# A change to a kernel

A Trainium2 kernel in raw Bass. Each change is traced through the code before it is run; then its result is given, and at the end why.

## The inputs

From the reference program:

~~~python
D_MODEL = 2048
BATCH = 1
SEQ = 256
DEPTH = 2
PLE_DIM = 256
D_FF = 4 * D_MODEL
EPS = 1e-6
NEG = -1e30
FORCE_BONUS = 1e6
LRU_WIDTH = D_MODEL // 2
LRU_HEADS = 16
LRU_HEAD_DIM = LRU_WIDTH // LRU_HEADS
CONV_WIDTH = 4
LRU_C = 8.0
POOL_WIDTH = D_MODEL // 2
POOL_WINDOWS = (2, 4, 8, 16)
POOL_GROUPS = len(POOL_WINDOWS)
POOL_GROUP_DIM = POOL_WIDTH // POOL_GROUPS
AB_IN = 2 * LRU_WIDTH + POOL_WIDTH
AB_MIX = LRU_WIDTH + POOL_WIDTH
N_HEADS = 16
HEAD_DIM = D_MODEL // N_HEADS
N_KV = 4
HPG = N_HEADS // N_KV
KV_WIDTH = N_KV * HEAD_DIM
CMP_LEN = 32
CMP_STRIDE = 16
CMP_HIDDEN = 512
SEL_LEN = 64
SEL_TOPN = 16
WINDOW = 512
N_BRANCH = 3
Q_BLOCK = 32
C_MIX = N_HEADS * HEAD_DIM
C_IN = C_MIX + 6 * KV_WIDTH + N_BRANCH * N_HEADS
N_EVEN = (DEPTH + 1) // 2
N_ODD = DEPTH // 2
HEAD_DIM_2 = 128
N_HEADS_2 = D_MODEL // HEAD_DIM_2
A_Q_HEADS = N_HEADS_2 // 2
A_KV_HEADS = A_Q_HEADS // 4
A_HALF_WINDOW = 128
B_HEADS = N_HEADS_2 - A_Q_HEADS
C_HEADS = N_HEADS_2
GRID_W = 64
def setup_inputs(seed=0):
    out = dict(first_inputs(seed))
    for name, value in second_inputs(seed + 1).items():
        if name != "x":
            out[name + "_2"] = value
    return out
def setup_inputs(seed=0):
    import zlib
    import numpy as np
    out = dict(_drawn_inputs(seed))
    spreads = {}
    factors = {'ab_conv_b': 3.252,
     'ab_b_rgate': 8.0,
     'ab_b_igate': 6.57,
     'c_cmp_pos_k': 8.0,
     'c_cmp_pos_v': 8.0,
     'ln_ple_g': 7.008,
     'ln_ab_2': 7.061,
     'sink_a_2': 8.0,
     'ln_c_2': 8.0,
     'rpb_c_2': 6.201,
     'ln_f_2': 2.854}
    for name, (base, spread) in spreads.items():
        noise = np.random.default_rng([zlib.crc32(name.encode()), seed]).standard_normal(out[name].shape)
        drawn = base * np.exp(spread * noise) if base else spread * noise
        out[name] = __import__('jax').numpy.asarray(drawn.astype(out[name].dtype))
    for name, factor in factors.items():
        out[name] = (out[name] * factor).astype(out[name].dtype)
    return out
~~~

## The kernel

This version passes the check below. Parts that the changes do not touch are left out, as marked.

~~~python
from contextlib import ExitStack
import numpy as np
import concourse.bass as bass
from concourse import mybir
ALU = mybir.AluOpType
ACT = mybir.ActivationFunctionType
AX_X = mybir.AxisListType.X
F32 = mybir.dt.float32
F32R = mybir.dt.float32r
P = 128
S = 256
TOK = S // P
D = 2048
KT = D // P
NW = 512
GT = 4
NCH = D // NW
HD = 128
NH = 16
# ... lines 20 to 23 left out
LT = LRU // P
PADC = 3
PADP = 16
NCMP = 15
NKV = 4
# ... lines 29 to 38 left out
CHUNK0 = {}
NC = 0
for _name, _n in ORDER:
    CHUNK0[_name] = NC
# ... lines 43 to 58 left out
def build(nc, A, out):
# ... lines 60 to 67 left out
    def sem(name):
        return ctx.enter_context(nc.semaphore(name))
# ... lines 70 to 73 left out
    ident = sb("ident", [P, P])
# ... lines 75 to 78 left out
    sinks = sb("sinks", [P, 8])
    bias_c = sb("bias_c", [P, NH, TOK, NCMP])
    valid_c = sb("valid_c", [P, TOK, NCMP])
    mask3 = sb("mask3", [P, S])
    kcmpT = sb("kcmpT", [P, NKV * NCMP])
    vcmp = sb("vcmp", [NCMP, NKV, HD])
    xc, rg, ig, th, _, xr, uT, pool_w = overlay(
# ... lines 86 to 89 left out
    z1, cT, chid, chidT, cw2, posT, blk = overlay(
# ... lines 91 to 93 left out
    _, gw_hi, gw = overlay(
        ("z1_", [P, TOK * W_C + 2 * NKV * S]), ("gw_hi", [P, GW], F32R), ("gw", [P, GW]))
    _, _, gw_lo = overlay(
# ... lines 97 to 108 left out
    stq, stk, stv, qkT, prob, prT, bias = overlay(
        ("stq", [P, TOK, 4, HD]), ("stk", [P, TOK, 4, HD]), ("stv", [NCMP, 4, HD]), ("qkT", [P, 2, 2 * S]),
        ("prob", [P, 2, TOK, S + 2]), ("prT", [P, 2, TOK, S]), ("bias", [P, 4, TOK, S]))
# ... lines 112 to 114 left out
    vecs = sb("vecs", [P, 9, LT])
    soft = sb("soft", [P, 4, LT])
    invcnt = sb("invcnt", [P, 4, PADP])
# ... lines 118 to 123 left out
    group_used = sem("group_used")
# ... lines 125 to 129 left out
    tlo_done = sem("tlo_done")
    kept = sem("kept")
    h_done = sem("h_done")
    hid_done = sem("hid_done")
    gp_done = sem("gp_done")
    sq_done = sem("sq_done")
    ms_done = sem("ms_done")
    root_done = sem("root_done")
# ... lines 138 to 143 stand in the diff
    dve_chain = sem("dve_chain")
    soft_exp = sem("soft_exp")
    m_tp = sem("m_tp")
    m_ev = sem("m_ev")
    gated = sem("gated")
    conv_step = sem("conv_step")
    conv_done = sem("conv_done")
# ... lines 151 to 165 left out
    cmp_in = sem("cmp_in")
    c_tp = sem("c_tp")
    c_ev = sem("c_ev")
    gw_hi_done = sem("gw_hi_done")
    gw_lo_done = sem("gw_lo_done")
# ... lines 171 to 179 left out
    cmp_ev = sem("cmp_ev")
    bias_in = [sem(f"bias_in{i}") for i in range(4)]
    bias_ok = sem("bias_ok")
    staged = [sem(f"staged{i}") for i in range(4)]
    staged_v = [sem(f"staged_v{i}") for i in range(4)]
    qk_tp = sem("qk_tp")
# ... lines 186 to 188 left out
    max_done = sem("max_done")
# ... lines 190 to 197 left out
    pv_mm = sem("pv_mm")
# ... lines 199 to 204 left out
    def split_act(act, C, n):
        act.wait_ge(landed[n % RAW], (C * 2 + n // RAW + 1) * 16)
        if not isinstance(C, int) or C * GT + n >= RING:
            act.wait_ge(group_used, C * GT + (n - RING + 1))
        act.activation(w_hi[:, n % RING], raw[:, n % RAW], ACT.Copy).then_inc(hi_done, 1)
    def split_dve(dve, C, n):
        dve.wait_ge(hi_done, C * GT + (n + 1))
        dve.tensor_tensor(w_lo[:, n % RING], raw[:, n % RAW], w_hi[:, n % RING].bitcast(F32),
                          ALU.subtract).then_inc(split_done, 1)
    def pe_group(pe, C, A0, n, lhs, tiles=None, then=None, width=NW, turn=None):
        hi, lo = lhs
        pe.wait_ge(split_done, C * GT + (n + 1))
        for t in range(TOK):
            if n == 0 and not (isinstance(A0, int) and A0 == 0):
                pe.wait_ge(acc_free[t], A0)
            for i in range(GT):
                kt = GT * n + i
                if tiles is not None and t == 0:
                    pe.wait_ge(tlo_done, tiles + (kt + 1))
# ... lines 224 to 233 left out
        mm.then_inc(group_used, 1)
    def pe_chunk(pe, C, A0, lhs, width=NW, turn=None, before=None):
# ... lines 236 to 239 left out
    def pe_tile(pe, T0, kt, src, ready):
        if ready is not None:
            ready(kt)
        pe.wait_ge(tlo_done, T0 + (kt - 1))
# ... lines 244 to 257 left out
    def pe_turn(pe, tr, c):
        def turn(i):
            if i == 0:
                tr.ready(pe, c)
            pe.wait_ge(tlo_done, c * 4 + (tr.T0 + i - 1))
# ... lines 263 to 273 left out
    def act_turn(act, tr, c):
        for i in range(GT):
            act.wait_ge(tp_done, c * 4 + (tr.T0 - KT + i + 1))
            act.activation(at_tile(tr.dst[0], c, i), tp[i % 2][:, 0:S], ACT.Copy, scale=gain_of(tr, c, i))\
                .then_inc(thi_done, 1)
    def dve_turn(dve, tr, c):
        for i in range(GT):
            dve.wait_ge(thi_done, c * 4 + (tr.T0 + i + 1))
            dve.scalar_tensor_tensor(
                out=at_tile(tr.dst[1], c, i), in0=tp[i % 2][:, 0:S], scalar=gain_of(tr, c, i),
                in1=at_tile(tr.dst[0], c, i).bitcast(F32), op0=ALU.mult, op1=ALU.subtract).then_inc(tlo_done, 1)
    def act_tiles(act, T0, hi, gain, tiles):
        for kt in tiles:
            act.wait_ge(tp_done, T0 - KT + (kt + 1))
            act.activation(hi[:, kt], tp[kt % 2][:, 0:S], ACT.Copy,
                           scale=1.0 if gain is None else gains[:, gain, kt:kt + 1]).then_inc(thi_done, 1)
    def dve_tiles(dve, T0, hi, lo, gain, tiles):
        for kt in tiles:
            dve.wait_ge(thi_done, T0 + (kt + 1))
            dve.scalar_tensor_tensor(
                out=lo[:, kt], in0=tp[kt % 2][:, 0:S], scalar=1.0 if gain is None else gains[:, gain, kt:kt + 1],
                in1=hi[:, kt].bitcast(F32), op0=ALU.mult, op1=ALU.subtract).then_inc(tlo_done, 1)
    def dve_means(dve, m, eps):
        dve.wait_ge(sq_done, TOK * (m + 1))
        dve.tensor_scalar(stat[:, 1], stat[:, 0], 1.0 / D, eps, ALU.mult, ALU.add).then_inc(ms_done, 1)
    def act_root(act, m):
        act.wait_ge(ms_done, m + 1)
        act.activation(stat[:, 2], stat[:, 1], ACT.Sqrt).then_inc(root_done, 1)
    def dve_rstd(dve, m):
        dve.wait_ge(root_done, m + 1)
        dve.reciprocal(rstd[:, :], stat[:, 2]).then_inc(rstd_done, 1)
    def act_project(act, C, A0, m, dst, func=ACT.Copy, width=NW):
        for t in range(TOK):
            if t == 0:
                act.wait_ge(acc0_done, A0 + 1)
                act.wait_ge(rstd_done, m + 1)
            else:
                act.wait_ge(group_used, C * GT + GT)
            act.activation(dst(t), acc[t][:, 0:width], func, scale=rstd[:, t:t + 1]).then_inc(acc_free[t], 1)
    def act_keep(act, A0, col):
        for t in range(TOK):
            act.wait_ge(acc_free[t], A0 + 1)
            act.activation(h[:, t, bass.ds(col, NW)], part[:, t, :], ACT.Copy).then_inc(kept, 1)
    def dve_residual(dve, C, A0, col, to_part=False):
        for t in range(TOK):
            if t == 0:
                dve.wait_ge(acc0_done, A0 + 1)
            else:
                dve.wait_ge(group_used, C * GT + GT)
            old = h[:, t, bass.ds(col, NW)]
            dve.tensor_tensor(part[:, t, :] if to_part else old, acc[t][:, :], old, ALU.add).then_inc(acc_free[t], 1)
    class Attention:
        def __init__(self, rounds, units, z, q_col, k_parts, unit0, cmp0, stage0, round0, table, gated=False,
                     silu_col=None, y_col=0, sink=False, masked=False, table0=0):
            self.rounds, self.units, self.z, self.q_col, self.k_parts = rounds, units, z, q_col, k_parts
            self.unit0, self.cmp0, self.stage0, self.round0 = unit0, cmp0, stage0, round0
            self.table, self.table0, self.gated, self.silu_col = table, table0, gated, silu_col
            self.y_col, self.sink, self.masked = y_col, sink, masked
            self.n = len(units)
            self.per_head = self.n // 4
            self.full = [u[0] == S for u in units]
            self.copies = 1 + len(k_parts(0))
        def U(self, i, u):
            return i * self.n + (self.unit0 + u)
# ... lines 338 to 343 left out
    for hh in range(4):
        ks = 2 * (hh % 2)
        units1 += [(S, hh, ks, (D + 3 * 512, HD), 1), (S, hh, ks + 1, (D + 5 * 512, HD), 2), (NCMP, hh, None, None, 0)]
    attn1 = Attention(NKV, units1, z1, 0, lambda hh: [(D + 2 * 512, HD, 2 * (hh % 2)), (D + 4 * 512, HD, 2 * (hh % 2) + 1)],
                      unit0=0, cmp0=0, stage0=0, round0=0, table=A["bias1"], gated=True)
    attn2a = Attention(2, [(S, hh, hh, (1280, HD), None) for hh in range(4)], z2, 0, lambda hh: [(1024, HD, hh)],
                       unit0=48, cmp0=16, stage0=12, round0=4, table=A["bias2"], silu_col=4608, sink=True)
    attn2b = Attention(2, [(S, hh, hh, (3584 + hh * HD, 512), None) for hh in range(4)], z2, 1536,
                       lambda hh: [(2560 + hh * HD, 512, hh)], unit0=56, cmp0=16, stage0=16, round0=6,
                       table=A["bias2"], table0=2, silu_col=5632, y_col=1024)
    attn3 = Attention(4, [(S, hh, hh, (4096 + hh * HD, 512), None) for hh in range(4)], z3, 0,
                      lambda hh: [(2048 + hh * HD, 512, hh)], unit0=64, cmp0=16, stage0=20, round0=8,
                      table=A["bias3"], silu_col=6144, masked=True)
# ... lines 357 to 385 stand in the diff
            pool.tensor_tensor(bias[:, hh], bias[:, hh], mask3[:, :].unsqueeze(1).broadcast_to([P, TOK, S]), ALU.add)\
                .then_inc(bias_ok, 1)
    def pe_qk(pe, at, i, u):
        r, hh, kk = u % 2, at.units[u][1], at.units[u][2]
        pe.wait_ge(staged[hh], at.in_slot(i))
        some(pe, qk_ev, at.U(i, u - 1))
        for t in range(TOK):
            mm = pe.transpose(tp[r][:, t * P:(t + 1) * P], stq[:, t, hh, :], ident[:, :])
        if kk is not None:
            for t in range(TOK):
                mm = pe.transpose(tp[r][:, S + t * P:S + (t + 1) * P], stk[:, t, kk, :], ident[:, :])
        mm.then_inc(qk_tp, 1)
    def pe_scores(pe, at, i, u):
        r, w = u % 2, at.units[u][0]
        pe.wait_ge(qk_ev, at.U(i, u + 1))
        some(pe, max_done, at.U(i, u - 1))
        for t in range(TOK):
            rhs = qkT[:, r, S:2 * S] if at.full[u] else kcmpT[:, bass.ds(i * NCMP, NCMP)]
            mm = pe.matmul(pa[:, r, t * S:t * S + w], qkT[:, r, t * P:(t + 1) * P], rhs, start=True, stop=True)
        mm.then_inc(s_mm, 1)
    def pe_turn_p(pe, at, i, u):
        r = u % 2
        if at.full[u]:
            pe.wait_ge(exp_done, at.U(i, u + 1))
        else:
            pe.wait_ge(pmask, at.M(i, u + 1))
        some(pe, p_ev, at.U(i, u - 1))
# ... lines 413 to 420 left out
    def pe_apply(pe, at, i, u):
        r = u % 2
        pe.wait_ge(p_ev, at.U(i, u + 1))
        some(pe, y_done, at.U(i, u - 1))
        for t in range(TOK):
            if at.full[u]:
                c0, per = at.units[u][3]
# ... lines 428 to 430 left out
            else:
                if t == 0:
                    pe.wait_ge(staged_v[at.units[u][1]], i * 16 + 16)
                mm = pe.matmul(acc[r][:, t * P:(t + 1) * P], prT[0:NCMP, r, 0, t * P:(t + 1) * P],
                               stv[:, at.units[u][1], :], start=True, stop=True)
        mm.then_inc(pv_mm, 1)
    def act_qk(act, at, i, u):
        r = u % 2
        w = 2 * S if at.full[u] else S
        act.wait_ge(qk_tp, at.U(i, u + 1))
        some(act, s_mm, at.U(i, u - 1))
        act.activation(qkT[:, r, 0:w], tp[r][:, 0:w], ACT.Copy, scale=QSCALE ** 0.5).then_inc(qk_ev, 1)
    def act_exp(act, at, i, u):
        r, w = u % 2, at.units[u][0] + (1 if at.sink else 0)
        act.wait_ge(neg_done, at.U(i, u + 1))
# ... lines 446 to 450 left out
    def act_turn_p(act, at, i, u):
        r = u % 2
        act.wait_ge(p_tp, at.U(i, u + 1))
        some(act, pv_mm, at.U(i, u - 1))
        if at.full[u]:
            act.activation(prT[:, r].rearrange("p a b -> p (a b)"), pa[:, 2 + r, :], ACT.Copy).then_inc(p_ev, 1)
        else:
            act.activation(prT[0:NCMP, r, 0, :], pa[0:NCMP, 2 + r, 0:S], ACT.Copy).then_inc(p_ev, 1)
    def dve_max(dve, at, i, u):
        w, hh, r = at.units[u][0], at.units[u][1], u % 2
        dve.wait_ge(s_mm, at.U(i, u + 1))
# ... lines 462 to 464 left out
        else:
            dve.wait_ge(bias_in[hh], i * 16 + (at.round0 + 1) * 16)
# ... lines 467 to 470 left out
        if at.full[u]:
# ... lines 472 to 475 left out
            m.then_inc(max_done, 1)
        else:
# ... lines 478 to 481 left out
            dve.tensor_reduce(small[:, 0, r], prob[:, r, :, 0:w], AX_X, ALU.max).then_inc(max_done, 1)
        dve.wait_ge(max_done, at.U(i, u + 1))
        some(dve, exp_done, at.U(i, u - 1))
        if at.sink:
            dve.tensor_scalar(small[:, 1, r], small[:, 0, r], sink, -1.0, ALU.max, ALU.mult).then_inc(neg_done, 1)
        else:
            dve.tensor_scalar(small[:, 1, r], small[:, 0, r], -1.0, None, ALU.mult).then_inc(neg_done, 1)
    def dve_factor(dve, at, i, u):
        r = u % 2
        dve.wait_ge(exp_done, at.U(i, u + 1))
# ... lines 492 to 496 left out
        if at.gated:
            gate = z1[:, :, bass.ds(i * 4 + (C_GATES + at.units[u][4] * NH + at.units[u][1]), 1)]
            dve.wait_ge(rden_done, at.U(i, u + 1))
            dve.tensor_tensor(small[:, 4, r], small[:, 3, r], gate.rearrange("p t a -> p (t a)"), ALU.mult)\
                .then_inc(coef_done, 1)
    def dve_y(dve, at, i, u):
        r, hh = u % 2, at.units[u][1]
        begins = u % at.per_head == 0
        dve.wait_ge(pv_mm, at.U(i, u + 1))
        if at.gated:
            dve.wait_ge(coef_done, at.U(i, u + 1))
            if not begins:
                dve.wait_ge(y_done, at.U(i, u))
        else:
            dve.wait_ge(rden_done, at.U(i, u + 1))
# ... lines 512 to 543 left out
    def each_round(eng, at, body):
        body(eng, at, 0)
        with eng.Fori(1, at.rounds) as i:
            body(eng, at, i)
    TILES_BEFORE = {AHEAD + 1: range(0, 8), AHEAD + 2: range(8, 12), AHEAD + 3: range(12, 16)}
    def act_splits(act, C, tr=None, c=None, tiles=None, squares=None):
# ... lines 550 to 557 left out
    def dve_splits(dve, C, tr=None, c=None, tiles=None, means=None):
# ... lines 559 to 566 left out
    def act_product(act, name, ends, tiles=None, last=False, turn=None, turn0=None, squares=None, root=None):
        C0, A0 = CHUNK0[name], ACC0[name]
        act_splits(act, C0, turn0, NCH - 1, tiles, squares)
        if root is not None:
            act_root(act, root)
        c = 0
        for count, end in ends:
            if c == 0:
                if end:
                    end(C0, A0, 0)
                c, count = 1, count - 1
            if last and c + count == dict(ORDER)[name]:
                count -= 1
            if count:
                with act.Fori(c - 1, c + count - 1) as j:
                    act_splits(act, j + (C0 + 1), turn, j)
                    if end:
                        end(j + (C0 + 1), j + (A0 + 1), j + 1)
            c += count
        if last:
            split_act(act, C0 + c, AHEAD)
            if ends[-1][1]:
                ends[-1][1](C0 + c, A0 + c, c)
# ... lines 590 to 605 left out
    def pe_product(pe, name, lhs, src=None, run=None, ready=None, x_ready=None, turn=None, turn0=None,
# ... lines 607 to 610 left out
        else:
            if x_ready:
                x_ready()
            for n in range(GT):
                if turn0 and n == GT - 1:
                    pe.wait_ge(tlo_done, turn0.T0 + KT)
# ... lines 617 to 622 left out
    def freed(eng, name, n, t=None):
        for tt in (range(TOK) if t is None else [t]):
            eng.wait_ge(acc_free[tt], ACC0[name] + n)
# ... lines 626 to 636 left out
    turn_gate = Turn("gate0", aT, 3, by_gate(0))
# ... lines 638 to 658 left out
    def pe_mlp(pe, l):
        C0, A0 = CHUNK0[f"mlp{l}"], ACC0[f"mlp{l}"]
        def quarter(j, last):
# ... lines 662 to 665 left out
            for n in range(GT):
                if n == GT - 1:
                    pe.wait_ge(tlo_done, tr.T0 + KT)
# ... lines 669 to 692 left out
    def pool_mlp(pool, l):
        A0 = ACC0[f"mlp{l}"]
        with pool.Fori(0, MLP_N) as j:
            with pool.Fori(0, NCH) as c:
                for t in range(TOK):
                    pool.wait_ge(acc_free[t], c + j * 8 + (A0 + 1))
                    pool.tensor_tensor(part[:, t, :], part[:, t, :], part[:, t, :], ALU.mult).then_inc(hid_done, 1)
# ... lines 700 to 712 left out
    def act_round_p(act, l):
        act.wait_ge(p_in, 16 * (l + 1))
        act.activation(pT_hi[:, :, :], pT[:, :, :], ACT.Copy).then_inc(p_hi, 1)
    def dve_split_p(dve, l):
        dve.wait_ge(p_hi, l + 1)
        dve.tensor_tensor(pT_lo[:, :, :], pT[:, :, :], pT_hi[:, :, :].bitcast(F32), ALU.subtract).then_inc(p_lo, 1)
    def act_proj(act, l, m):
        C0, A0 = CHUNK0[f"proj{l}"], ACC0[f"proj{l}"]
        for n in range(NCH):
# ... lines 722 to 724 left out
            if n == 2:
                act_norm(act, m, lambda: act.wait_ge(kept, 8 + 24 * l))
            if n == 3:
                act_root(act, m)
            for t in range(TOK):
                if t == 0:
                    act.wait_ge(acc0_done, A0 + n + 1)
                else:
                    act.wait_ge(group_used, C0 * GT + n + 1)
                act.activation(proj[:, t, n * NW:(n + 1) * NW], acc[t][:, :], ACT.Copy).then_inc(acc_free[t], 1)
# ... lines 735 to 741 left out
    def pe_proj(pe, l):
        C0, A0 = CHUNK0[f"proj{l}"], ACC0[f"proj{l}"]
        pe.wait_ge(p_lo, l + 1)
        for n in range(NCH):
# ... lines 746 to 754 left out
            mm.then_inc(group_used, 1)
# ... lines 756 to 758 left out
        pe.wait_ge(tlo_done, turn_out[l].T0 + KT)
    def act_gate_end(act, l, m):
        def end(C, A_, c):
# ... lines 762 to 764 left out
            if l == 0:
                for t in range(TOK):
                    act.wait_ge(h_done, c * 2 + (t + 1))
                    act.activation(h[:, t, bass.ds(c * NW, NW)], part[:, t, :], ACT.Copy).then_inc(kept, 1)
# ... lines 769 to 776 left out
    def dve_gate_end(dve, l):
        def end(C, A_, c):
            for t in range(TOK):
                dve.wait_ge(gp_done, c * 2 + (l * 8 + t + 1))
                old = h[:, t, bass.ds(c * NW, NW)]
                dve.tensor_tensor(part[:, t, :] if l == 0 else old, old, gpart[:, t, :], ALU.add).then_inc(h_done, 1)
        return end
    def residual_end(dve, to_part=False):
        return lambda C, A_, c: dve_residual(dve, C, A_, c * NW, to_part)
    def put(z, base=0):
        return lambda c: (lambda t: z[:, t, bass.ds(c * NW + base, NW)])
    def project_end(act, m, z, func=ACT.Copy):
        return lambda C, A_, c: act_project(act, C, A_, m, put(z)(c), func)
    def act_norm(act, m, wait):
        wait()
        if m > 0:
            act.wait_ge(ms_done, m)
        for t in range(TOK):
            if t > 0:
                act.wait_ge(sq_done, TOK * m + t)
            act.activation(pa[:, :, :].rearrange("p a b -> p (a b)"), h[:, t, :], ACT.Square,
                           accum_out=stat[:, 0, t:t + 1]).then_inc(sq_done, 1)
    block = ctx.enter_context(nc.Block())
    @block.sync
    def _(sp):
        for g in range(RAW):
            sp.dma_start(raw[:, g].rearrange("p a b -> p (a b)"), wstream[g]).then_inc(landed[g], 16)
        def stream(first, last):
            with sp.Fori(first, last) as i:
                for g in range(RAW):
                    sp.wait_ge(split_done, i * RAW + (g + 1 - RAW))
# ... lines 808 to 826 stand in the diff
        sp.wait_ge(out_done, 16)
        sp.wait_ge(rpb_out, 16 * RPB_DMAS)
    @block.gpsimd
# ... lines 830 to 835 stand in the diff
                               w.rearrange("(j a) i o -> a i j o", a=2)[half]).then_inc(bd_in, 16)
# ... lines 837 to 842 stand in the diff
        pool.wait_ge(pool_step, 1)
        pool.tensor_tensor(pw1[:, :, 3:N], pw0[:, 2:8, 3:N], pw0[:, 2:8, 1:N - 2], ALU.add).then_inc(pool_step, 1)
        pool.wait_ge(pool_step, 2)
        pool.tensor_tensor(pw0[:, 4:8, 7:N], pw1[:, 2:6, 7:N], pw1[:, 2:6, 3:N - 4], ALU.add).then_inc(pool_step, 1)
        pool.wait_ge(pool_step, 3)
        pool.tensor_tensor(pw1[:, 4:6, 15:N], pw0[:, 6:8, 15:N], pw0[:, 6:8, 7:N - 8], ALU.add).then_inc(pool_step, 1)
        pool.wait_ge(pool_step, 4)
        for g, s in enumerate((pw0[:, 0:2], pw1[:, 0:2], pw0[:, 4:6], pw1[:, 4:6])):
            win = 2 << g
            pool.tensor_tensor(s[:, :, PADP:2 * PADP], s[:, :, PADP:2 * PADP],
                               invcnt[:, g, :].unsqueeze(1).broadcast_to([P, 2, PADP]), ALU.mult).then_inc(pool_step, 1)
            pool.tensor_scalar(s[:, :, 2 * PADP:], s[:, :, 2 * PADP:], 1.0 / win, None, ALU.mult).then_inc(pool_step, 1)
            pool.wait_ge(pool_step, 4 + 3 * g + 2)
            pool.tensor_tensor(uT[:, 2 * g:2 * g + 2, PADP:], s[:, :, PADP:], uT[:, 2 * g:2 * g + 2, PADP:],
                               ALU.subtract).then_inc(pool_step, 1)
        pool.wait_ge(mix_lo, 6)
        pool.wait_ge(pool_mm, 8)
        pool.dma_start(pT[:, :, :], A["pT"][0].rearrange("(k p) s -> p k s", p=P)).then_inc(p_in, 16)
        b3 = A["bias3"]
        for hh in range(NH):
            for r in range(4):
                t, half = r // 2, r % 2
                src = bass.AP(tensor=A["rpb"].tensor, offset=(hh * 15 + 7 - r) * 64 * 128 + 63,
                              ap=[[127, 64], [64 * 128, 4], [1, 64]])
                dst = b3[hh // 4, half * 64:half * 64 + 64, bass.ds((hh % 4) * 512 + t * S, S)]\
                    .rearrange("p (k c) -> p k c", k=4)
                pool.dma_start(dst, src).then_inc(rpb_out, 16)
        pool_mlp(pool, 0)
        pool_gate(pool, 0)
        freed(pool, "c_in", 1)
        pool.dma_start(gw[:, :], A["gate_w"]).then_inc(cmp_in, 16)
        pool.dma_start(posT[:, :, :], A["posT"].rearrange("a d l -> d a l")).then_inc(cmp_in, 16)
        pool.wait_ge(cmp_in, 32)
        pool.memset(blk[:, CL * M:], 0.0).then_inc(blk_done, 1)
        for kv in range(2):
            pool.wait_ge(c_ev, kv * 4 + 4)
            if kv == 1:
                pool.wait_ge(gates_done, 1)
                pool.dma_start(cw2[:, 0], A["w2_k"].rearrange("(f p) d -> p f d", p=P)).then_inc(cmp_in, 16)
                pool.dma_start(cw2[:, 1], A["w2_v"].rearrange("(f p) d -> p f d", p=P)).then_inc(cmp_in, 16)
# ... lines 883 to 891 left out
        pool.wait_ge(tlo_done, TILE0["y1"] + KT)
        pool.dma_start(pT[:, :, :], A["pT"][1].rearrange("(k p) s -> p k s", p=P)).then_inc(p_in, 16)
        pool_mlp(pool, 1)
        pool_gate(pool, 1)
        pool.dma_start(gfull[:, :], A["g1"]).then_inc(g_in, 16)
        each_round(pool, attn3, pool_mask)
        pool.wait_ge(tlo_done, TILE0["c2_out"] + KT)
        pool.dma_start(gfull[:, :], A["g2"]).then_inc(g_in, 16)
    @block.scalar
    def _(act):
        act.dma_start(gains[:, :, :], A["gains"]).then_inc(gains_in, 16)
# ... lines 903 to 915 stand in the diff
            act.wait_ge(x_in[n], 16)
            for kt in range(GT * n, GT * (n + 1)):
                act.activation(aT_hi[:, kt], xT[:, kt], ACT.Copy, scale=gains[:, 0, kt:kt + 1]).then_inc(thi_done, 1)
# ... lines 919 to 931 stand in the diff
                act.wait_ge(m_tp, k + 1)
                dst = xr[:, k, PADC:] if k < LT else uT[:, k - LT, PADP:]
                act.activation(dst, tp[k % 2][:, 0:S], ACT.Copy).then_inc(m_ev, 1)
        def decays(half):
            for q in range(GT):
                j = GT * half + q
                act.wait_ge(gates_mm, j + 1)
                act.activation(rg[:, j], pa[:, q, 0:S], ACT.Sigmoid, bias=vecs[:, 5, j:j + 1])
                act.activation(ig[:, j], pa[:, q, S:2 * S], ACT.Sigmoid, bias=vecs[:, 6, j:j + 1]).then_inc(gates_sg, 1)
            act.wait_ge(gates_sg, GT * (half + 1))
            tiles = range(GT * half, GT * (half + 1))
            for j in tiles:
                e = act.activation(th[:, j], rg[:, j], ACT.Tanh, scale=soft[:, 2, j:j + 1])
            e.then_inc(tanh_done, 1)
            for j in tiles:
                e = act.activation(rg[:, j], rg[:, j], ACT.Exp, scale=soft[:, 3, j:j + 1])
            e.then_inc(decay_done, 1)
        def root(half):
            act.wait_ge(lru_dve, LRU_STEPS * half + 3)
            t = th[:, GT * half:GT * (half + 1), :]
            act.activation(t, t, ACT.Sqrt, scale=2.0).then_inc(lru_root, 1)
        def round_lru(half):
            act.wait_ge(gated, GT * (half + 1))
            act.wait_ge(group_used, CHUNK0["ab_in"] * GT + 5 * GT + 3 + half)
            act.activation(aT_hi[:, LT + GT * half:LT + GT * (half + 1), :], xc[:, GT * half:GT * (half + 1), :],
                           ACT.Copy).then_inc(mix_hi, 1)
# ... lines 958 to 964 stand in the diff
            if c in (2, 3):
                decays(c - 2)
# ... lines 967 to 974 stand in the diff
            if c == 5:
                for g in range(4):
                    act.wait_ge(pool_mm, 2 * g + 2)
                    act.wait_ge(group_used, (C0 + 5) * GT + g // 2 + 1)
                    for j in (2 * g, 2 * g + 1):
                        e = act.activation(aT_hi[:, j, :], pa[:, g, (j % 2) * S:(j % 2 + 1) * S], ACT.Copy,
                                           scale=vecs[:, 8, j:j + 1])
                    e.then_inc(mix_hi, 1)
        round_lru(0)
        C0, A0 = CHUNK0["ab_out"], ACC0["ab_out"]
# ... lines 985 to 989 left out
        act_round_p(act, 0)
        with act.Fori(0, NCH - 1) as j:
            act_splits(act, j + (C0 + 1), turn_out[0], j)
            act_keep(act, j + (A0 + 1), j * NW + NW)
        act_proj(act, 0, 1)
        act_mlp(act, 0, 1)
        def tiles_of(run, gain=None):
# ... lines 997 to 1006 stand in the diff
            act.activation(blk_hi[kv][:, a], blk[:, a], ACT.Copy).then_inc(blk_hi_done, 1)
        def hidden_end(kv):
            act.wait_ge(group_used, B + (V_GROUP, CMP_GROUPS)[kv])
            if kv == 1:
                act.wait_ge(chid_tp, 1)
            act.activation(chid[:, :], acc[kv][0:M, :], ACT.Gelu_apprx_tanh).then_inc(chid_done, 1)
        split_act(act, C, AHEAD)
# ... lines 1014 to 1017 left out
        for m in range(AHEAD + 1, CMP_GROUPS + AHEAD):
            if m == AHEAD + 2:
                act.wait_ge(gates_tp, 1)
                for t in range(TOK):
                    e = act.activation(z1[:, t, C_GATES:W_C], acc[1][:, t * P:t * P + NG], ACT.Sigmoid,
                                       scale=rstd[:, t:t + 1])
# ... lines 1024 to 1032 left out
            split_act(act, C, m)
        act_attention(act, attn1)
        def out_end(C, A_, c):
            act_keep(act, A_, c * NW)
# ... lines 1037 to 1041 left out
        act_product(act, "gate1", [(4, act_gate_end(act, 1, 5))], turn0=turn_mlp[1],
                    squares=lambda: act_norm(act, 5, lambda: act.wait_ge(kept, 40)), root=5)
        act_norm(act, 6, lambda: act.wait_ge(h_done, 16))
        act_root(act, 6)
        act_product(act, "ab2_in", [(9, project_end(act, 7, z2)), (4, project_end(act, 7, z2, ACT.Silu))],
                    tiles_of("ab2_in", 6), squares=lambda: act_norm(act, 7, lambda: act.wait_ge(fin_done, 1)), root=7)
        act_attention(act, attn2a)
        act_attention(act, attn2b)
        act_product(act, "ab2_out", [(4, None)], tiles_of("ab2_out"))
        act_product(act, "c2_in", [(12, project_end(act, 8, z3)), (4, project_end(act, 8, z3, ACT.Silu))],
                    tiles_of("c2_in", 7), squares=lambda: act_norm(act, 8, lambda: freed(act, "ab2_out", 4)), root=8)
        act_attention(act, attn3)
        act_product(act, "c2_out", [(4, None)], tiles_of("c2_out"), last=True)
        act_norm(act, 9, lambda: freed(act, "c2_out", 4))
        act_root(act, 9)
    @block.vector
    def _(dve):
        chain = [0]
        def link(ins):
            chain[0] += 1
            ins.then_inc(dve_chain, 1)
            dve.wait_ge(dve_chain, chain[0])
        lam, mag, y, sp, neg = vecs[:, 7], soft[:, 0], soft[:, 1], soft[:, 2], soft[:, 3]
        def split_x(n):
            if n == 0:
                dve.wait_ge(gains_in, 16)
            dve.wait_ge(x_in[n], 16)
            for kt in range(GT * n, GT * (n + 1)):
                dve.wait_ge(thi_done, kt + 1)
                dve.scalar_tensor_tensor(out=aT_lo[:, kt], in0=xT[:, kt], scalar=gains[:, 0, kt:kt + 1],
                                         in1=aT_hi[:, kt].bitcast(F32), op0=ALU.mult, op1=ALU.subtract)\
                    .then_inc(tlo_done, 1)
        for n in range(AHEAD):
# ... lines 1075 to 1084 stand in the diff
            link(dve.tensor_tensor(y, y, sp, ALU.mult))
            link(dve.tensor_tensor(mag, y, y, ALU.mult))
            link(dve.tensor_scalar(sp, mag, 1.0 / 19, None, ALU.mult))
            for n in range(17, 1, -2):
                link(dve.scalar_tensor_tensor(out=sp, in0=sp, scalar=1.0 / n, in1=mag, op0=ALU.add, op1=ALU.mult))
            link(dve.scalar_tensor_tensor(out=sp, in0=sp, scalar=1.0, in1=y, op0=ALU.add, op1=ALU.mult))
            link(dve.tensor_scalar(mag, lam, -1.0, 0.0, ALU.mult, ALU.max))
# ... lines 1092 to 1098 stand in the diff
            else:
                dve.wait_ge(m_ev, 2 * GT)
            tiles = range(GT * half, GT * (half + 1))
            for k in range(4):
                for q, j in enumerate(tiles):
                    if k == 0:
                        dve.tensor_scalar(xc[:, j], xr[:, j, 0:S], vecs[:, 0, j:j + 1], vecs[:, 4, j:j + 1],
                                          ALU.mult, ALU.add).then_inc(conv_step, 1)
                    else:
                        dve.wait_ge(conv_step, 12 * half + GT * (k - 1) + q + 1)
                        d = dve.scalar_tensor_tensor(out=xc[:, j], in0=xr[:, j, k:k + S], scalar=vecs[:, k, j:j + 1],
                                                     in1=xc[:, j], op0=ALU.mult, op1=ALU.add)
                        d.then_inc(*((conv_done, 4) if k == 3 else (conv_step, 1)))
        def lru_inputs(half):
# ... lines 1113 to 1121 left out
            dve.tensor_tensor(th[:, a, :], th[:, a, :], w, ALU.mult).then_inc(lru_dve, 1)
            dve.wait_ge(gates_sg, GT * (half + 1))
            dve.tensor_tensor(ig[:, a, :], ig[:, a, :], xc[:, a, :], ALU.mult).then_inc(lru_dve, 1)
        def lru(half):
# ... lines 1126 to 1129 left out
            dve.tensor_tensor(ig[:, a, :], ig[:, a, :], th[:, a, :], ALU.mult).then_inc(lru_dve, 1)
            dve.wait_ge(lru_dve, n + 5)
            dve.wait_ge(decay_done, half + 1)
            for j in range(GT * half, GT * (half + 1)):
                s = dve.tensor_tensor_scan(xc[:, j], rg[:, j], ig[:, j], 0.0, ALU.mult, ALU.add)
            s.then_inc(lru_dve, 1)
        def gate_tiles(half):
            dve.wait_ge(lru_dve, LRU_STEPS * (half + 1))
            for j in range(GT * half, GT * (half + 1)):
                dve.wait_ge(m_tp, 2 * LT + j + 1)
                dve.tensor_tensor(xc[:, j], tp[j % 2][:, 0:S], xc[:, j], ALU.mult).then_inc(gated, 1)
        def split_lru(half):
            dve.wait_ge(mix_hi, 5 + half)
            a, b = slice(GT * half, GT * (half + 1)), slice(LT + GT * half, LT + GT * (half + 1))
            dve.tensor_tensor(aT_lo[:, b, :], xc[:, a, :], aT_hi[:, b, :].bitcast(F32), ALU.subtract)\
                .then_inc(mix_lo, 1)
        C0 = CHUNK0["ab_in"]
        for c in range(6):
            split_dve(dve, C0 + c, AHEAD)
# ... lines 1149 to 1154 stand in the diff
                gate_tiles(0)
            split_dve(dve, C0 + c, AHEAD + 2)
            if c in (3, 4):
# ... lines 1158 to 1165 stand in the diff
                d = dve.scalar_tensor_tensor(out=aT_lo[:, j, :], in0=pa[:, g, (j % 2) * S:(j % 2 + 1) * S],
                                             scalar=vecs[:, 8, j:j + 1], in1=aT_hi[:, j, :].bitcast(F32),
                                             op0=ALU.mult, op1=ALU.subtract)
            d.then_inc(mix_lo, 1)
        split_lru(0)
        C0, A0 = CHUNK0["ab_out"], ACC0["ab_out"]
        for n in range(AHEAD, AHEAD + GT):
# ... lines 1173 to 1178 left out
        with dve.Fori(0, NCH - 1) as j:
# ... lines 1180 to 1185 left out
        dve_product(dve, "gate0", dve_gate_end(dve, 0), turn=turn_gate, turn0=turn_mlp[0], norm=(2, 1e-6))
        def kv_tiles(half):
            for n in range(NKV * half, NKV * (half + 1)):
                dve.wait_ge(c_tp, n + 1)
                dve.tensor_copy(cT[:, half, n % NKV, :], tp[n % 2][:, 0:S]).then_inc(c_ev, 1)
        dve_product(dve, "c_in", None, turn0=turn_gate, norm=(3, 1e-6), stop=8)
        for half in range(2):
            for n in range(AHEAD, AHEAD + GT):
# ... lines 1194 to 1201 stand in the diff
            dve.tensor_tensor(blk_lo[kv][:, a], blk[:, a], blk_hi[kv][:, a].bitcast(F32), ALU.subtract)\
                .then_inc(blk_lo_done, 1)
        def hidden_tiles(kv):
            dve.wait_ge(chid_tp, kv + 1)
            if kv == 1:
                dve.wait_ge(cmp_mm, 1)
            dve.tensor_copy(chidT[:, 0:HID // P * M], tp[0][:, 0:HID // P * M]).then_inc(chid_ev, 1)
        def compressed(kv):
            dve.wait_ge(cmp_mm, kv + 1)
            if kv == 0:
                dve.tensor_scalar(kcmpT[:, :], tp[1][:, 0:M], QSCALE ** 0.5, None, ALU.mult).then_inc(cmp_ev, 1)
            else:
                dve.tensor_copy(vcmp[:, :, :], tp[1][0:NCMP, :].rearrange("n (g d) -> n g d", g=NKV)).then_inc(cmp_ev, 1)
        C = CHUNK0["cmp_k"]
        split_dve(dve, C, AHEAD)
# ... lines 1217 to 1220 left out
        for m in range(AHEAD + 1, CMP_GROUPS + AHEAD):
# ... lines 1222 to 1227 left out
            split_dve(dve, C, m)
# ... lines 1229 to 1251 left out
        dve_product(dve, "ab2_in", None, tiles_of("ab2_in", 6), norm=(7, 1e-5))
# ... lines 1253 to 1255 left out
        dve_product(dve, "c2_in", None, tiles_of("c2_in", 7), norm=(8, 1e-5))
# ... lines 1257 to 1260 left out
    def _(pe):
        def mixer_turn(c):
            def turn(i):
# ... lines 1264 to 1268 left out
                elif k >= 18:
                    pe.wait_ge(gated, k - 17)
# ... lines 1271 to 1294 left out
        def before_group(c):
            def before(n):
                if c == 0:
                    pe.wait_ge(tlo_done, GT * (n + 1))
# ... lines 1299 to 1327 left out
        for half in range(2):
            pe_chunk(pe, CHUNK0["c_in"] + 8 + half, ACC0["c_in"] + 8 + half, aT, turn=kv_turn(half))
        B = CHUNK0["cmp_k"] * GT
        pe.wait_ge(gw_lo_done, 1)
# ... lines 1332 to 1342 left out
        def hidden_turn(kv):
            pe.wait_ge(chid_done, kv + 1)
            if kv == 0:
                pe.wait_ge(c_ev, 8)
                pe.wait_ge(cmp_in, 64)
            else:
                pe.wait_ge(cmp_ev, 1)
# ... lines 1350 to 1363 left out
        for m in range(CMP_GROUPS):
# ... lines 1365 to 1383 left out
            mm.then_inc(group_used, 1)
        hidden_turn(1)
        second_product(1)
        pe.wait_ge(cmp_ev, 2)
        pe_attention(pe, attn1)
        pe_product(pe, "c_out", aT, z1, "y1", once(lambda: pe.wait_ge(y_done, attn2a.unit0)), turn=turn_out[1])
        pe_proj(pe, 1)
        pe_mlp(pe, 1)
        pe_product(pe, "gate1", bT, turn0=turn_mlp[1])
        pe_product(pe, "ab2_in", aT, h, "ab2_in", once(lambda: pe.wait_ge(fin_done, 1)))
        pe_attention(pe, attn2a)
        pe_attention(pe, attn2b)
        pe_product(pe, "ab2_out", aT, z2, "ab2_out", once(lambda: pe.wait_ge(y_done, attn3.unit0)))
        pe_product(pe, "c2_in", aT, h, "c2_in", after_residual(pe, "ab2_out"))
# ... lines 1398 to 1404 stand in the diff
GW = KT * NG + 20
BW = M + 8
BLK = CL * M + 8
BLK_PARTS = slice(0, 8 * M + 8), slice(8 * M + 8, BLK)
V_GROUP, CMP_GROUPS = 8, 16
def _stream(w, rows=None):
    k, n = w.shape
# ... lines 1412 to 1415 left out
def _layout(a):
# ... lines 1417 to 1432 left out
    c_in = a["c_w_in"][0]
# ... lines 1434 to 1467 left out
    def table(b):
# ... lines 1469 to 1484 left out
    o["mask3"] = np.tile(np.where(inside, 0.0, neg), (2, 4)).astype(f)
# ... lines 1486 to 1488 left out
def kernel(**inputs):
# ... lines 1490 to 1493 left out
    A = {k: nc.dram_tensor(f"in_{k}", v.shape, mybir.dt.from_np(v.dtype), kind="ExternalInput").ap()
         for k, v in arrays.items()}
    A["bias3"] = nc.dram_tensor("bias3", (4, P, 4 * TOK * S), F32, kind="Internal").ap()
# ... lines 1497 to 1500 left out
~~~

## The check

Each version is built for the chip and then run in the instruction-level simulator with its race detector on. The run must end, and the outputs must be finite and agree with the reference within bounds. A version can fail by a data race, a semaphore race, a deadlock, NaN or inf, wrong values, a read of memory that it has not written, or a refusal by the build. The simulator fills memory that was never written with NaN and refuses most reads of bytes that still belong to an earlier tile.

## Change 1, to the kernel above

~~~diff
--- before.py
+++ after.py
@@ -138,6 +138,7 @@
     rstd_done = sem("rstd_done")
     x_in = [sem(f"x_in{n}") for n in range(GT)]
     gains_in = sem("gains_in")
+    x_row_in = sem("x_row_in")
     const_in = sem("const_in")
     bd_zero = sem("bd_zero")
     bd_in = sem("bd_in")
@@ -357,29 +358,28 @@
     def some(eng, s, value, least=1):
         if not isinstance(value, int) or value >= least:
             eng.wait_ge(s, value)
+    def stage_qk(sp, at, i, hh):
+        last_use = at.U(i, (hh + 1) * at.per_head - at.n)
+        some(sp, qk_tp, last_use if not at.gated else at.U(i, (hh + 3) * at.per_head - at.n) if hh < 2
+             else at.U(i, (hh - 1) * at.per_head))
+        sp.dma_start(stq[:, :, hh, :], at.z[:, :, bass.ds(i * 512 + (at.q_col + hh * HD), HD)])\
+            .then_inc(staged[hh], 16)
+        for col, per, slot in at.k_parts(hh):
+            sp.dma_start(stk[:, :, slot, :], at.z[:, :, bass.ds(i * per + col, HD)]).then_inc(staged[hh], 16)
+    def stage_v(sp, at, i, hh):
+        some(sp, pv_mm, at.U(i, (hh + 1) * at.per_head - at.n))
+        sp.dma_start(stv[:, hh, :], vcmp[:, bass.ds(i, 1), :].rearrange("n a d -> n (a d)")).then_inc(staged_v[hh], 16)
+    def stage_bias(sp, at, i, hh):
+        some(sp, max_done, at.U(i, (hh + 1) * at.per_head - at.n))
+        sp.dma_start(bias[:, hh].rearrange("p t k -> p (t k)"),
+                     at.table[bass.ds(i + at.table0, 1), :, hh * 512:(hh + 1) * 512].rearrange("a p n -> (a p) n"))\
+            .then_inc(bias_in[hh], 16)
     def sp_round(sp, at, i):
-        peeled = at.gated and isinstance(i, int)
-        def stage_v(hh):
-            sp.dma_start(stv[:, hh, :], vcmp[:, bass.ds(i, 1), :].rearrange("n a d -> n (a d)")).then_inc(staged_v[hh], 16)
         for hh in range(4):
-            last_use = at.U(i, (hh + 1) * at.per_head - at.n)
-            some(sp, qk_tp, last_use if not at.gated else at.U(i, (hh + 3) * at.per_head - at.n) if hh < 2
-                 else at.U(i, (hh - 1) * at.per_head))
-            sp.dma_start(stq[:, :, hh, :], at.z[:, :, bass.ds(i * 512 + (at.q_col + hh * HD), HD)])\
-                .then_inc(staged[hh], 16)
-            for col, per, slot in at.k_parts(hh):
-                sp.dma_start(stk[:, :, slot, :], at.z[:, :, bass.ds(i * per + col, HD)]).then_inc(staged[hh], 16)
-            if at.gated and not peeled:
-                some(sp, pv_mm, last_use)
-                stage_v(hh)
-            some(sp, max_done, last_use)
-            sp.dma_start(bias[:, hh].rearrange("p t k -> p (t k)"),
-                         at.table[bass.ds(i + at.table0, 1), :, hh * 512:(hh + 1) * 512].rearrange("a p n -> (a p) n"))\
-                .then_inc(bias_in[hh], 16)
-        if peeled:
-            sp.wait_ge(cmp_ev, 2)
-            for hh in range(4):
-                stage_v(hh)
+            stage_qk(sp, at, i, hh)
+            if at.gated:
+                stage_v(sp, at, i, hh)
+            stage_bias(sp, at, i, hh)
     def pool_mask(pool, at, i):
         for hh in range(4):
             pool.wait_ge(bias_in[hh], i * 16 + (at.round0 + 1) * 16)
@@ -808,19 +808,38 @@
                     sp.dma_start(raw[:, g].rearrange("p a b -> p (a b)"),
                                  wstream[bass.ds(i * RAW + g, 1)].rearrange("g p n -> (g p) n"))\
                         .then_inc(landed[g], 16)
+        def heads(stage, at):
+            for hh in range(4):
+                stage(sp, at, 0, hh)
+        def more_rounds(at, first=1):
+            with sp.Fori(first, at.rounds) as i:
+                sp_round(sp, at, i)
         at1, at2, at3 = (CHUNK0[x] * GT // RAW + 2 for x in ("c_out", "ab2_out", "c2_out"))
-        stream(1, at1)
+        stream(1, at1 - 1)
         freed(sp, "gates", 1)
         sp.wait_ge(group_used, CHUNK0["cmp_k"] * GT + CMP_GROUPS)
-        each_round(sp, attn1, sp_round)
+        heads(stage_qk, attn1)
+        heads(stage_bias, attn1)
+        stream(at1 - 1, at1)
+        sp.wait_ge(cmp_ev, 2)
+        heads(stage_v, attn1)
+        more_rounds(attn1)
         stream(at1, at2)
+        freed(sp, "ab2_in", 12)
+        sp.wait_ge(group_used, (CHUNK0["ab2_in"] + 12) * GT + 2)
+        heads(stage_qk, attn2a)
         freed(sp, "ab2_in", 13)
-        each_round(sp, attn2a, sp_round)
-        each_round(sp, attn2b, sp_round)
+        heads(stage_bias, attn2a)
+        more_rounds(attn2a)
+        more_rounds(attn2b, 0)
         stream(at2, at3)
+        freed(sp, "c2_in", 15)
+        sp.wait_ge(group_used, (CHUNK0["c2_in"] + 15) * GT + 2)
+        heads(stage_qk, attn3)
         freed(sp, "c2_in", 16)
         sp.wait_ge(rpb_out, 16 * RPB_DMAS)
-        each_round(sp, attn3, sp_round)
+        heads(stage_bias, attn3)
+        more_rounds(attn3)
         stream(at3, NC * GT // RAW)
         sp.wait_ge(fin_done, 2)
         sp.dma_start(out.rearrange("b (t p) d -> p (b t) d", p=P), h[:, :, :]).then_inc(out_done, 16)
@@ -830,6 +849,7 @@
     def _(pool):
         pool.memset(bd[:, :, :, :], 0.0).then_inc(bd_zero, 1)
         pool.wait_ge(bd_zero, 1)
+        pool.wait_ge(tlo_done, KT)
         for n, w in enumerate((A["w_r"], A["w_i"])):
             for half in range(2):
                 pool.dma_start(bd[half * 64:half * 64 + 64, n, :, half * 64:half * 64 + 64],
@@ -837,6 +857,7 @@
         pool.memset(uT[:, :, 0:PADP], 0.0).then_inc(pads_zero, 1)
         pool.wait_ge(m_ev, 2 * LT)
         pool.wait_ge(pads_zero, 1)
+        pool.wait_ge(const_in, 16 * LATE_LOADS)
         pool.wait_ge(lru_dve, 2 * LRU_STEPS)
         N = PADP + S
         pool.tensor_tensor(pw0[:, :, 1:N], uT[:, :, 1:N], uT[:, :, 0:N - 1], ALU.add).then_inc(pool_step, 1)
@@ -903,13 +924,11 @@
         for n in range(GT):
             act.dma_start(xT[:, GT * n:GT * (n + 1), :], A["xT"].rearrange("(g k p) s -> g p k s", p=P, k=GT)[n])\
                 .then_inc(x_in[n], 16)
-        loads = [(ident[:, :], A["ident"]), (h[:, :, :], A["x"].rearrange("b (t p) d -> p (b t) d", p=P)),
-                 (vecs[:, :, :], A["vecs"]), (invcnt[:, :, :], A["invcnt"]), (pool_w[:, :, :], A["pool_w"]),
-                 (sinks[:, :], A["sinks"]), (bias_c[:, :, :, :], A["bias_c"]), (valid_c[:, :, :], A["valid_c"]),
-                 (mask3[:, :], A["mask3"])]
-        assert len(loads) == LOADS
-        for dst, src in loads:
-            act.dma_start(dst, src).then_inc(const_in, 16)
+        loads = [(ident[:, :], A["ident"]), (vecs[:, :, :], A["vecs"]),
+                 (h[:, :, :], A["x"].rearrange("b (t p) d -> p (b t) d", p=P))]
+        late = [(invcnt[:, :, :], A["invcnt"]), (pool_w[:, :, :], A["pool_w"]), (sinks[:, :], A["sinks"]),
+                (bias_c[:, :, :, :], A["bias_c"]), (valid_c[:, :, :], A["valid_c"]), (mask3[:, :], A["mask3"])]
+        assert len(loads) == LOADS and len(late) == LATE_LOADS
         def round_x(n):
             if n == 0:
                 act.wait_ge(gains_in, 16)
@@ -919,13 +938,10 @@
         for n in range(AHEAD):
             round_x(n)
             split_act(act, 0, n)
+            if n == 1:
+                for dst, src in loads:
+                    act.dma_start(dst, src).then_inc(x_row_in, 16)
         round_x(AHEAD)
-        def first():
-            act.wait_ge(const_in, 16 * LOADS)
-            act_norm(act, 0, lambda: None)
-            act.wait_ge(dve_chain, 1)
-            act.activation(soft[:, 1], soft[:, 0], ACT.Exp, scale=-1.0).then_inc(soft_exp, 1)
-            act_root(act, 0)
         def mixer_tiles(c):
             for i in range(GT):
                 k = GT * c + i
@@ -958,7 +974,16 @@
         C0, A0 = CHUNK0["ab_in"], ACC0["ab_in"]
         for c in range(6):
             split_act(act, C0 + c, AHEAD)
+            if c == 0:
+                act_norm(act, 0, lambda: act.wait_ge(x_row_in, 16 * LOADS))
             split_act(act, C0 + c, AHEAD + 1)
+            if c == 0:
+                act_root(act, 0)
+            if c == 1:
+                for dst, src in late:
+                    act.dma_start(dst, src).then_inc(const_in, 16)
+                act.wait_ge(dve_chain, 1)
+                act.activation(soft[:, 1], soft[:, 0], ACT.Exp, scale=-1.0).then_inc(soft_exp, 1)
             if 1 <= c <= 4:
                 mixer_tiles(c - 1)
             split_act(act, C0 + c, AHEAD + 2)
@@ -967,8 +992,6 @@
             if c in (3, 4):
                 root(c - 3)
             split_act(act, C0 + c, AHEAD + 3)
-            if c == 0:
-                first()
             if c > 0:
                 act.wait_ge(m_tp, GT * c)
             act_project(act, C0 + c, A0 + c, 0, lambda t: part[:, t, :], ACT.Copy if c < 4 else ACT.Gelu_apprx_tanh)
@@ -997,10 +1020,13 @@
             return lambda tiles: act_tiles(act, TILE0[run], aT_hi, gain, tiles)
         act_product(act, "gate0", [(4, act_gate_end(act, 0, 2))], turn=turn_gate, turn0=turn_mlp[0],
                     squares=lambda: act_norm(act, 2, lambda: act.wait_ge(kept, 16)), root=2)
-        act_product(act, "c_in", [(10, project_end(act, 3, z1))], turn0=turn_gate,
+        def round_gates(C, A_, c):
+            act_project(act, C, A_, 3, put(z1)(c))
+            act.wait_ge(cmp_in, 32)
+            act.activation(gw_hi[:, :], gw[:, :], ACT.Copy).then_inc(gw_hi_done, 1)
+        act_product(act, "c_in", [(8, project_end(act, 3, z1)), (1, round_gates), (1, project_end(act, 3, z1))],
+                    turn0=turn_gate,
                     squares=lambda: act_norm(act, 3, lambda: act.wait_ge(kept, 24)), root=3)
-        act.wait_ge(cmp_in, 32)
-        act.activation(gw_hi[:, :], gw[:, :], ACT.Copy).then_inc(gw_hi_done, 1)
         C, B = CHUNK0["cmp_k"], CHUNK0["cmp_k"] * GT
         def round_blocks(kv, part):
             a = BLK_PARTS[part]
@@ -1075,10 +1101,7 @@
             split_x(n)
             split_dve(dve, 0, n)
         split_x(AHEAD)
-        def first():
-            dve.wait_ge(const_in, 16 * LOADS)
-            link(dve.scalar_tensor_tensor(out=mag, in0=lam, scalar=-1.0, in1=lam, op0=ALU.mult, op1=ALU.max))
-            dve_means(dve, 0, 1e-6)
+        def decay_rates():
             dve.wait_ge(soft_exp, 1)
             link(dve.tensor_scalar(sp, y, 2.0, None, ALU.add))
             link(dve.reciprocal(sp, sp))
@@ -1092,7 +1115,6 @@
             link(dve.scalar_tensor_tensor(out=sp, in0=sp, scalar=2.0, in1=mag, op0=ALU.mult, op1=ALU.add))
             link(dve.tensor_scalar(neg, sp, -8.0, None, ALU.mult))
             link(dve.tensor_scalar(sp, sp, 8.0, None, ALU.mult))
-            dve_rstd(dve, 0)
         def conv(half):
             if half == 0:
                 dve.wait_ge(m_ev, GT)
@@ -1149,6 +1171,8 @@
             if c in (3, 4):
                 lru_inputs(c - 3)
             split_dve(dve, C0 + c, AHEAD + 1)
+            if c == 0:
+                dve_means(dve, 0, 1e-6)
             if c in (1, 2):
                 conv(c - 1)
             if c == 5:
@@ -1158,8 +1182,14 @@
                 lru(c - 3)
             split_dve(dve, C0 + c, AHEAD + 3)
             if c == 0:
-                first()
+                dve_rstd(dve, 0)
+                dve.wait_ge(x_row_in, 16 * LOADS)
+                link(dve.scalar_tensor_tensor(out=mag, in0=lam, scalar=-1.0, in1=lam, op0=ALU.mult, op1=ALU.max))
                 link(dve.memset(xr[:, :, 0:PADC], 0.0))
+            if c == 1:
+                decay_rates()
+            if c == 5:
+                dve.wait_ge(const_in, 16 * LATE_LOADS)
         for g in range(4):
             dve.wait_ge(mix_hi, g + 1)
             for j in (2 * g, 2 * g + 1):
@@ -1194,8 +1224,9 @@
                 if n == AHEAD + 2:
                     kv_tiles(half)
                 split_dve(dve, CHUNK0["c_in"] + 8 + half, n)
-        dve.wait_ge(gw_hi_done, 1)
-        dve.tensor_tensor(gw_lo[:, :], gw[:, :], gw_hi[:, :].bitcast(F32), ALU.subtract).then_inc(gw_lo_done, 1)
+            if half == 0:
+                dve.wait_ge(gw_hi_done, 1)
+                dve.tensor_tensor(gw_lo[:, :], gw[:, :], gw_hi[:, :].bitcast(F32), ALU.subtract).then_inc(gw_lo_done, 1)
         def split_blocks(kv, part):
             a = BLK_PARTS[part]
             dve.wait_ge(blk_hi_done, 2 * kv + part + 1)
@@ -1398,7 +1429,7 @@
         pe_attention(pe, attn3)
         pe_product(pe, "c2_out", aT, z3, "c2_out", once(lambda: pe.wait_ge(y_done, attn3.unit0 + 16)))
     ctx.close()
-LOADS = 9
+LOADS, LATE_LOADS = 3, 6
 RPB_DMAS = NH * 4
 LRU_STEPS = 6
 M = NKV * NCMP
~~~

### Trace

1. The diff, hunk by hunk.
   - New semaphore `x_row_in`.
   - `sp_round` is split into `stage_qk` (`stq`, `stk`, `staged`), `stage_v` (`stv`, `staged_v`) and `stage_bias` (`bias`, `bias_in`). The peeled first round is no longer one loop.
   - SP: the stream before attn1 is cut at `at1 - 1`. All four `stage_qk`, then all four `stage_bias`, then `stream(at1 - 1, at1)`, then `stage_v`. attn2a and attn3 stage q and k before their last chunk is freed.
   - Pool: `bd` loads wait for `tlo_done` 16, and window sums wait for `const_in` 96.
   - ACT: three loads on `x_row_in`, six late loads on `const_in`. Norm, root and the soft exponential are spread over chunks 0 and 1. `gw_hi` is written after c_in chunk 8.
   - DVE: means, rstd and `decay_rates` move, and `gw_lo` moves between the halves.
   - `LOADS` is 3 and `LATE_LOADS` is 6.

2. The early loads: who orders `ident`, `vecs` and `h`? ACT waits for `x_row_in` 48, the full sum of three DMAs, before `act_norm` at c = 0. DVE waits for 48 before reading `lam`. The mixer transposes take `part`, written by `act_project` after that ACT wait, so `ident` is in place once PE sees the projection. The Trainium skill, DMA: Bandwidth & Descriptors, says only the full increment shows the data landed, and both waits use full sums. No fault here.

3. The chain at c = 0. ACT: split 3, norm (`sq_done` 2), split 4, root (waits `ms_done` 1). DVE: split 3, split 4, means, later rstd. `act_project` waits for `rstd_done` 1. No cycle. DVE `link(mag)` brings `dve_chain` to 1 in chunk 0, and ACT waits for it in chunk 1, then raises `soft_exp`. That closes too.

4. Formerly rstd came after the whole decay chain, so ACT's project wait covered `soft[:, 2:4]`. What covers `decays(0)` in chunk 2 now? `C * 2 + n // RAW` with GT = 4 gives RAW = 2. ACT splits group 8 + 5 = 13 before `decays(0)`. The load of group 13 waited for `split_done` 12, so DVE had split group 11, which it issues after `decay_rates`, whose every `link` waits for completion. Ordered through SP and `landed[1]`.

5. Late loads: `invcnt` is read by Pool after `const_in` 96. `pool_w` feeds PE products of Pool's sums; the PE lines that wait are left out, though a wait on Pool's results would carry the order. DVE waits for 96 at c = 5, ahead of the attention constants.

6. c_in: ends (8, 1, 1) run chunk 0, then trips j = 0..6, j = 7 with `round_gates`, and j = 8. `cmp_in` 32 comes from two Pool DMAs that need only c_in chunk 0. The next increments need `gates_done`, hence come later. DVE waits for `gw_hi_done` after splitting chunk 8's group 3, and PE can finish chunk 8, so ACT gets there. The tenants under `gw_lo` are left out; nothing printed shows a conflict.

7. SP before attn1. `at1 = CHUNK0["c_out"] * 2 + 2`. Stream trip i loads groups 2i and 2i + 1, so `stream(1, at1 - 1)` ends with c_out groups 0 and 1. Trip `at1 - 1` carries c_out groups 2 and 3 and is now issued after `heads(stage_qk, attn1)` and `heads(stage_bias, attn1)`. Does anything before or inside those heads need group 2?

8. AHEAD: ACT and DVE split x for n in range(AHEAD) and then AHEAD, and the four x groups have to be covered (PE waits up to `tlo_done` 16), so AHEAD = 3. ACT's compression loop is `for m in range(AHEAD + 1, CMP_GROUPS + AHEAD)`, so m = 4..18, ending in `split_act(act, C, m)`. The 16 groups from cmp_k precede c_out, so m = 16, 17, 18 are c_out groups 0, 1, 2. `ORDER` is left out, but the compression count is 16 groups and the prefetch must run on into the next product. At m = 18 ACT waits `landed[0]` for (2C + 9 + 1) * 16. That is trip 2C + 9 = 2(C + 4) + 1 = `at1 - 1`. `act_attention(act, attn1)` stands after this loop, so no `act_qk` of attn1 runs before c_out group 2 has landed.

9. Now `stage_qk` for i = 0. attn1 has 12 units, `per_head` 3, `unit0` 0.
   - hh = 0: U(0, 9 - 12) = -3, skipped.
   - hh = 1: U(0, 12 - 12) = 0, skipped.
   - hh = 2: U(0, (2 - 1) * 3) = 3, so `wait_ge(qk_tp, 3)`.
   - hh = 3: `wait_ge(qk_tp, 6)`.
   
   The wait is real: k slots 0 and 1 are reused by head 2.

10. Can `qk_tp` reach 3 while SP holds there? PE unit 0: `qk_ev` bound -1, skipped. Unit 1: bound 0, skipped. Unit 2: `some(pe, qk_ev, at.U(i, 1))` waits for `qk_ev` 1. That increment comes from `act_qk` of unit 0, inside `act_attention`. PE also waits for `cmp_ev` 2 before attention, which does not help. So `qk_tp` can reach 2 at most.

11. The cycle: SP waits at head 2 for `qk_tp` 3; PE needs `qk_ev` 1; ACT stands at `split_act(act, C, 18)` on `landed[0]`; that DMA is SP's own later `stream(at1 - 1, at1)`. No other engine raises `landed[0]`. The old order streamed up to `at1` first, which let ACT enter attention. A cycle on every schedule.

12. The biases also matter: `dve_max` of unit 0 is a full unit of head 0, and its bias is now issued only after the `qk_tp` 6 wait, so the first round is tight there too. The bias branch is partly left out; the finding does not rest on it.

13. attn2a and attn3: four units, `per_head` 1. For attn2a the bounds are U(0, hh + 1 - 4) = 45..48, all attn1 units, already done; attn3's are 61..64, likewise. Those early heads do not wait on their own attention.

14. Weighing. The startup and c_in moves close on printed waits. The SP reordering gives a certain wait cycle at the start of attn1, before any wrong output could appear. Forecast: the run or the build's check stops in a deadlock.

Verdict before the run: it deadlocks (chance of passing: 4 in 100).

### Result

The version deadlocked.

~~~text
DeadlockException: Deadlock detected!
simulate(): machine quiescent with 14 timeline(s) still parked — deadlock:
  Core 0: SP waits for PE, PE waits for ACT, ACT waits for SP.
  The program has branches, so an instruction said to be still to come may never run.
  Core 0: SP is stuck at I-89 (DMACopy, kernel.py:365): qk_tp (Sem179) is 2 and must be >= 3. PE I-10899 (Matmult, kernel.py:393) would add 1, but comes 4 instructions after I-10894, where PE is stuck; 45 more instructions would add to it.
  Core 0: PE is stuck at I-10894 (Matmult, kernel.py:404): qk_ev (Sem180) is 0 and must be >= 1. ACT I-2242 (Activation, kernel.py:442) would add 1, but comes 2 instructions after I-2239, where ACT is stuck; 47 more instructions would add to it.
  Core 0: ACT is stuck at I-2239 (EventSemaphore, just before kernel.py:210): landed0 (Sem100) is 1968 and must be >= 1984. SP I-106 (DMACopy, kernel.py:808) would add 16, but comes 12 instructions after I-89, where SP is stuck; 3 more instructions would add to it.
  Core 0: PL is stuck at I-771 (DMACopy, kernel.py:914): tlo_done (Sem111) is 128 and must be >= 144. DVE I-6075 (TensorScalarPtr, kernel.py:294) would add 1, but comes 357 instructions after I-5408, where DVE is stuck; 111 more instructions would add to it.
  Core 0: DVE is stuck at I-5408 (TensorTensor, kernel.py:213): hi_done (Sem102) is 246 and must be >
~~~

## Trying a fix

Steps 9 to 11 found it: SP holds at `qk_tp` 3 (it is 2), PE at `qk_ev` 1, ACT at `landed0` 1984 (it is 1968), which SP's later `stream(at1 - 1, at1)` would raise. That trip must follow heads 0 and 1, and precede heads 2 and 3.

~~~diff
--- before.py
+++ after.py
@@ -809,6 +809,6 @@
                                  wstream[bass.ds(i * RAW + g, 1)].rearrange("g p n -> (g p) n"))\
                         .then_inc(landed[g], 16)
-        def heads(stage, at):
-            for hh in range(4):
+        def heads(stage, at, which=range(4)):
+            for hh in which:
                 stage(sp, at, 0, hh)
         def more_rounds(at, first=1):
@@ -819,7 +819,10 @@
         freed(sp, "gates", 1)
         sp.wait_ge(group_used, CHUNK0["cmp_k"] * GT + CMP_GROUPS)
-        heads(stage_qk, attn1)
-        heads(stage_bias, attn1)
+        heads(stage_qk, attn1, range(2))
+        heads(stage_bias, attn1, range(2))
         stream(at1 - 1, at1)
+        for hh in range(2, 4):
+            stage_qk(sp, attn1, 0, hh)
+            stage_bias(sp, attn1, 0, hh)
         sp.wait_ge(cmp_ev, 2)
         heads(stage_v, attn1)
~~~

Heads 0 and 1 wait for nothing of their own, so SP reaches the last trip, ACT gets `landed0` 1984 and enters attention, and `qk_tp` can reach 3 and 6. After that trip the order is the one that passed before. The new risk is the early `bias` writes of heads 0 and 1: the tenants of that overlay are left out. The later attentions and the rest of the change have also not been run past this point. Chance of passing: 82 in 100.

The patched version passed the check.

The run confirms that the cycle is gone and the whole order passes; the patched version was not run on a chip. It cures the fault and gives up issuing heads 2 and 3 and their biases before the last trip. Their biases need not have moved: their bounds are skipped. "That trip must follow heads 0 and 1" is false for correctness: it may precede all four heads; only the overlap needs that order.

## Why change 1 failed

The rule comes from the code and the message: a queue must not wait for progress that needs an instruction it issues later. Before the change `stream(1, at1)` stood ahead of the same head waits and protected them. By the code a chip would hang too (not run).

The trace in hindsight. The forecast was right. Steps 8 to 11 decided it.

Step 10 holds. The message adds that PE stopped just before unit 2's `some(pe, qk_ev, at.U(i, 1))`, at the wait for the same `qk_ev` 1 in `pe_scores` of unit 0.

Step 6 says DVE waits "after splitting chunk 8's group 3"; with AHEAD 3 the loop ends at n = 6, which is group 2 of chunk 9.

Step 8 inferred AHEAD and the chunk order, whose defining lines are left out; the message's `landed0` and `hi_done` values agree with both. Steps 5 and 6 also rested partly on left-out lines, and the patched version keeps those parts. Step 12's doubt about the late bias was not run alone; the patched version issues the biases of heads 0 and 1 before the last trip, and those of heads 2 and 3 each after its own head's q and k.

To carry over. When instructions on one queue are moved ahead of others, such as a prefetch stream, evaluate every wait that moves with them, conditional waits in the first round included. Then check whether any engine that must satisfy it first needs something that the queue now issues later.
